# Small early reads of four input tensors added to ScalarE's opening DMA sequence, beside the gain loads

A Trainium2 kernel in raw Bass, reviewed for correctness before it was run.

## The reference

~~~python
import jax, jax.numpy as jnp
from jax import lax
import numpy as np
D_MODEL = 1024
BATCH = 1
SEQ = 512
DEPTH = 1
DEC_BATCH = 1
DEC_SEQ = 32
PAST_LEN = 1024
CHUNK = 64
D_MIX = D_MODEL
D_MLSTM = D_MIX // 2
D_RET = D_MIX - D_MLSTM
H_M = 4
H_R = 4
DH_M = D_MLSTM // H_M
DH_R = D_RET // H_R
D_FF = ((8 * D_MODEL // 3 + 255) // 256) * 256
D_IN = 4 * D_MLSTM + 4 * D_RET + 2 * H_M
ROPE_BASE = 10000.0
EPS = 1e-6
GN_EPS = 1e-5
LOG_GAMMA = np.log(1.0 - 2.0 ** (-5.0 - np.arange(H_R))).astype(np.float32)
kernel_name = "hymba_mlstm_retention_macaron_stream_step"
def rms_norm(x, g):
    xf = x.astype(jnp.float32)
    y = xf * lax.rsqrt(jnp.mean(xf * xf, axis=-1, keepdims=True) + EPS)
    return (y * g.astype(jnp.float32)).astype(x.dtype)
def swiglu(x, wg, wu, wd):
    return (jax.nn.silu(x @ wg) * (x @ wu)) @ wd
def heads(a, n_heads):
    b, s, _ = a.shape
    return a.reshape(b, s, n_heads, -1).transpose(0, 2, 1, 3)
def head_group_norm(h, g):
    mu = jnp.mean(h, axis=-1, keepdims=True)
    var = jnp.mean(jnp.square(h - mu), axis=-1, keepdims=True)
    hn = (h - mu) * lax.rsqrt(var + GN_EPS)
    b, nh, s, d = h.shape
    return hn.transpose(0, 2, 1, 3).reshape(b, s, nh * d) * g.astype(jnp.float32)
def rope(x, pos):
    half = x.shape[-1] // 2
    inv = ROPE_BASE ** (-jnp.arange(half, dtype=jnp.float32) / half)
    ang = pos.astype(jnp.float32)[:, None] * inv[None, :]
    cos, sin = jnp.cos(ang), jnp.sin(ang)
    x1, x2 = x[..., :half], x[..., half:]
    return jnp.concatenate([x1 * cos - x2 * sin, x1 * sin + x2 * cos], axis=-1)
def mlstm_chunk(carry, inp):
    C, n, m = carry
    q, k, v, ig, lf = inp
    L = q.shape[2]
    b = jnp.cumsum(lf, axis=-1)
    causal = jnp.tril(jnp.ones((L, L), dtype=bool))
    logw = jnp.where(causal, b[..., :, None] - b[..., None, :] + ig[..., None, :], -jnp.inf)
    log_prev = b + m[..., None]
    m_t = jnp.maximum(log_prev, jnp.max(logw, axis=-1))
    w = jnp.exp(logw - m_t[..., None])
    a = jnp.exp(log_prev - m_t)
    s = jnp.einsum('bhtd,bhsd->bhts', q, k) * w
    num = a[..., None] * jnp.einsum('bhtd,bhde->bhte', q, C) + jnp.einsum('bhts,bhse->bhte', s, v)
    den = a * jnp.einsum('bhtd,bhd->bht', q, n) + jnp.sum(s, axis=-1)
    h = num / jnp.maximum(jnp.abs(den), jnp.exp(-m_t))[..., None]
    m_last = m_t[..., -1]
    w_last = jnp.exp(b[..., -1:] - b + ig - m_last[..., None])
    a_last = jnp.exp(b[..., -1] + m - m_last)
    C_new = a_last[..., None, None] * C + jnp.einsum('bhs,bhsd,bhse->bhde', w_last, k, v)
    n_new = a_last[..., None] * n + jnp.einsum('bhs,bhsd->bhd', w_last, k)
    return (C_new, n_new, m_last), h
def retention_chunk(R, inp):
    q, k, v = inp
    L = q.shape[2]
    lg = jnp.asarray(LOG_GAMMA)
    idx = jnp.arange(L, dtype=jnp.float32)
    diff = idx[:, None] - idx[None, :]
    decay = jnp.where(diff >= 0, jnp.exp(lg[:, None, None] * jnp.maximum(diff, 0.0)), 0.0)
    scores = jnp.einsum('bhtd,bhsd->bhts', q, k) * decay
    inner = jnp.einsum('bhts,bhse->bhte', scores, v)
    cross = jnp.exp(lg[:, None] * (idx + 1.0))
    out = inner + cross[:, :, None] * jnp.einsum('bhtd,bhde->bhte', q, R)
    tail = jnp.exp(lg[:, None] * (L - 1.0 - idx))
    R_new = jnp.exp(lg * L)[:, None, None] * R + jnp.einsum('hs,bhsd,bhse->bhde', tail, k, v)
    return R_new, out
def chunked_scan(step, state, seqs, L):
    def to_blocks(a):
        bsz, nh, s = a.shape[:3]
        return jnp.moveaxis(a.reshape(bsz, nh, s // L, L, *a.shape[3:]), 2, 0)
    state, out = lax.scan(step, state, tuple(to_blocks(a) for a in seqs))
    out = jnp.moveaxis(out, 0, 2)
    bsz, nh, nc, l, d = out.shape
    return state, out.reshape(bsz, nh, nc * l, d)
def hybrid_mixer(hn, pos, C, n, m, R, w_in, b_gates, g_gn_mlstm, g_gn_ret, w_out):
    f32 = jnp.float32
    S = hn.shape[1]
    L = min(CHUNK, S)
    proj = jnp.einsum('bsd,de->bse', hn, w_in).astype(f32)
    sizes = [D_MLSTM] * 4 + [D_RET] * 4 + [H_M, H_M]
    offs = np.cumsum(sizes)[:-1].tolist()
    mq, mk, mv, mo, rq, rk, rv, rg, i_pre, f_pre = jnp.split(proj, offs, axis=-1)
    bg = b_gates.astype(f32)
    q = heads(mq, H_M)
    k = heads(mk, H_M) * (DH_M ** -0.5)
    v = heads(mv, H_M)
    ig = jnp.transpose(i_pre + bg[:H_M], (0, 2, 1))
    lf = jnp.transpose(jax.nn.log_sigmoid(f_pre + bg[H_M:]), (0, 2, 1))
    (C_new, n_new, m_new), h_m = chunked_scan(mlstm_chunk, (C, n, m), (q, k, v, ig, lf), L)
    y_m = jax.nn.sigmoid(mo) * head_group_norm(h_m, g_gn_mlstm)
    qr = rope(heads(rq, H_R), pos)
    kr = rope(heads(rk, H_R), pos) * (DH_R ** -0.5)
    vr = heads(rv, H_R)
    R_new, h_r = chunked_scan(retention_chunk, R, (qr, kr, vr), L)
    y_r = jax.nn.silu(rg) * head_group_norm(h_r, g_gn_ret)
    y = jnp.concatenate([y_m, y_r], axis=-1).astype(hn.dtype) @ w_out
    return y, (C_new, n_new, m_new, R_new)
def trunk_layer(x, pos, C, n, m, R, g_ffn1, w_ffn1_gate, w_ffn1_up, w_ffn1_down, g_mix, w_in, b_gates,
                g_gn_mlstm, g_gn_ret, w_out, g_ffn2, w_ffn2_gate, w_ffn2_up, w_ffn2_down):
    x = x + 0.5 * swiglu(rms_norm(x, g_ffn1), w_ffn1_gate, w_ffn1_up, w_ffn1_down)
    y, st = hybrid_mixer(rms_norm(x, g_mix), pos, C, n, m, R, w_in, b_gates, g_gn_mlstm, g_gn_ret, w_out)
    x = x + y
    x = x + 0.5 * swiglu(rms_norm(x, g_ffn2), w_ffn2_gate, w_ffn2_up, w_ffn2_down)
    return x, st
def setup_inputs(seed: int = 0) -> dict:
    key = jax.random.key(seed)
    ks = jax.random.split(key, 24)
    nrm = jax.random.normal
    gain = lambda k, d: 1.0 + 0.02 * nrm(k, (DEPTH, d), jnp.float32)
    b_gates = jnp.concatenate([
        0.1 * nrm(ks[10], (DEPTH, H_M), jnp.float32),
        jnp.linspace(3.0, 6.0, H_M, dtype=jnp.float32)[None, :] + 0.1 * nrm(ks[11], (DEPTH, H_M), jnp.float32)], axis=-1)
    return {
        "x_prompt": nrm(ks[0], (BATCH, SEQ, D_MODEL), jnp.float32),
        "x_sample": nrm(ks[1], (DEC_BATCH, DEC_SEQ, D_MODEL), jnp.float32),
        "state_mlstm_C": 0.1 * nrm(ks[2], (DEPTH, DEC_BATCH, H_M, DH_M, DH_M), jnp.float32),
        "state_mlstm_n": 0.1 * nrm(ks[3], (DEPTH, DEC_BATCH, H_M, DH_M), jnp.float32),
        "state_mlstm_m": 0.5 * nrm(ks[4], (DEPTH, DEC_BATCH, H_M), jnp.float32),
        "state_ret_R": 0.1 * nrm(ks[5], (DEPTH, DEC_BATCH, H_R, DH_R, DH_R), jnp.float32),
        "g_ffn1": gain(ks[6], D_MODEL),
        "w_ffn1_gate": nrm(ks[7], (DEPTH, D_MODEL, D_FF), jnp.float32) * D_MODEL ** -0.5,
        "w_ffn1_up": nrm(ks[8], (DEPTH, D_MODEL, D_FF), jnp.float32) * D_MODEL ** -0.5,
        "w_ffn1_down": nrm(ks[9], (DEPTH, D_FF, D_MODEL), jnp.float32) * D_FF ** -0.5,
        "g_mix": gain(ks[12], D_MODEL),
        "w_in": nrm(ks[13], (DEPTH, D_MODEL, D_IN), jnp.float32) * D_MODEL ** -0.5,
        "b_gates": b_gates,
        "g_gn_mlstm": gain(ks[14], D_MLSTM),
        "g_gn_ret": gain(ks[15], D_RET),
        "w_out": nrm(ks[16], (DEPTH, D_MIX, D_MODEL), jnp.float32) * D_MIX ** -0.5,
        "g_ffn2": gain(ks[17], D_MODEL),
        "w_ffn2_gate": nrm(ks[18], (DEPTH, D_MODEL, D_FF), jnp.float32) * D_MODEL ** -0.5,
        "w_ffn2_up": nrm(ks[19], (DEPTH, D_MODEL, D_FF), jnp.float32) * D_MODEL ** -0.5,
        "w_ffn2_down": nrm(ks[20], (DEPTH, D_FF, D_MODEL), jnp.float32) * D_FF ** -0.5,
        "g_final": 1.0 + 0.02 * nrm(ks[21], (D_MODEL,), jnp.float32),
    }
def reference(x_prompt, x_sample, state_mlstm_C, state_mlstm_n, state_mlstm_m, state_ret_R,
              g_ffn1, w_ffn1_gate, w_ffn1_up, w_ffn1_down, g_mix, w_in, b_gates, g_gn_mlstm, g_gn_ret,
              w_out, g_ffn2, w_ffn2_gate, w_ffn2_up, w_ffn2_down, g_final):
    f32 = jnp.float32
    Bp, Sp = x_prompt.shape[0], x_prompt.shape[1]
    pos_p = jnp.arange(Sp)
    pos_s = PAST_LEN + jnp.arange(x_sample.shape[1])
    hp, hs = x_prompt, x_sample
    new_p, new_s = [], []
    for l in range(DEPTH):
        w = (g_ffn1[l], w_ffn1_gate[l], w_ffn1_up[l], w_ffn1_down[l], g_mix[l], w_in[l], b_gates[l],
             g_gn_mlstm[l], g_gn_ret[l], w_out[l], g_ffn2[l], w_ffn2_gate[l], w_ffn2_up[l], w_ffn2_down[l])
        hp, sp = trunk_layer(hp, pos_p,
                             jnp.zeros((Bp, H_M, DH_M, DH_M), f32), jnp.zeros((Bp, H_M, DH_M), f32),
                             jnp.zeros((Bp, H_M), f32), jnp.zeros((Bp, H_R, DH_R, DH_R), f32), *w)
        hs, ss = trunk_layer(hs, pos_s,
                             state_mlstm_C[l].astype(f32), state_mlstm_n[l].astype(f32),
                             state_mlstm_m[l].astype(f32), state_ret_R[l].astype(f32), *w)
        new_p.append(sp)
        new_s.append(ss)
    y_prompt = rms_norm(hp, g_final)
    y_sample = rms_norm(hs, g_final)
    C_p = jnp.stack([s[0] for s in new_p])
    n_p = jnp.stack([s[1] for s in new_p])
    m_p = jnp.stack([s[2] for s in new_p])
    R_p = jnp.stack([s[3] for s in new_p])
    C_s = jnp.stack([s[0] for s in new_s])
    n_s = jnp.stack([s[1] for s in new_s])
    m_s = jnp.stack([s[2] for s in new_s])
    R_s = jnp.stack([s[3] for s in new_s])
    return (y_prompt, y_sample, C_p, n_p, m_p, R_p, C_s, n_s, m_s, R_s)
_drawn_inputs = setup_inputs
def setup_inputs(seed=0):
    import zlib
    import numpy as np
    out = dict(_drawn_inputs(seed))
    spreads = {}
    factors = {'g_ffn1': 3.336, 'g_gn_mlstm': 8.0, 'g_gn_ret': 7.545, 'g_ffn2': 8.0, 'g_final': 2.743}
    for name, (base, spread) in spreads.items():
        noise = np.random.default_rng([zlib.crc32(name.encode()), seed]).standard_normal(out[name].shape)
        drawn = base * np.exp(spread * noise) if base else spread * noise
        out[name] = __import__('jax').numpy.asarray(drawn.astype(out[name].dtype))
    for name, factor in factors.items():
        out[name] = (out[name] * factor).astype(out[name].dtype)
    return out
~~~

## The kernel before

This version passed the check below.

Parts that the change does not touch are left out, as marked.

~~~python
from contextlib import ExitStack
import numpy as np
import concourse.bass as bass
from concourse import mybir
ALU = mybir.AluOpType
ACT = mybir.ActivationFunctionType
F32 = mybir.dt.float32
F32R = mybir.dt.float32r
P = 128
H = 4
EPS = 1e-6
GN_EPS = 1e-5
PAST_LEN = 1024
ROPE_BASE = 10000.0
LOG_GAMMA = np.log(1.0 - 2.0 ** (-5.0 - np.arange(H))).astype(np.float32)
def shape_tables(tp, ts):
    t = tp + ts
    half = P // 2
    inv = (np.float32(ROPE_BASE) ** (-np.arange(half, dtype=np.float32) / half)).astype(np.float32)
    pos = np.concatenate([np.arange(tp), PAST_LEN + np.arange(ts)]).astype(np.float32)
    ang = inv[:, None] * pos[None, :]
    cos = np.cos(ang).astype(np.float32)
# ... lines 23 to 34 left out
def hybrid_trunk_step(nc, x_prompt, x_sample, state_mlstm_C, state_mlstm_n, state_mlstm_m, state_ret_R,
                      g_ffn1, w_ffn1_gate, w_ffn1_up, w_ffn1_down, g_mix, w_in, b_gates, g_gn_mlstm, g_gn_ret,
                      w_out, g_ffn2, w_ffn2_gate, w_ffn2_up, w_ffn2_down, g_final, tables,
                      y_prompt, y_sample, C_prompt, n_prompt, m_prompt, R_prompt, C_sample, n_sample, m_sample,
                      R_sample):
    TP, D = x_prompt.shape[1], x_prompt.shape[2]
    TS = x_sample.shape[1]
    T = TP + TS
    TH = T // 2
    DT = D // P
    F = w_ffn1_gate.shape[2]
    FT = F // P
    NC = TP // P
    CH = [slice(c * P, (c + 1) * P) for c in range(NC)] + [slice(TP, T)]
    V1 = P + 1
    assert D == 8 * P and T % 2 == 0 and TH <= 512 and TP == 512 and TS == 32
    STD = 4
    PAIRS = (range(0, 8), range(8, 18))
    FC, F0 = (12, FT - 12), (0, 12)
    DOWN_K = [[(0, 6), (6, 12)], [(0, 5), (5, FT - 12)]]
    UNITS_F, TILES_F = 2 * STD + 4 * DT, 2 * STD + 2 * DT
    U_F1 = 0
    U_GATE = U_F1 + UNITS_F
    U_IN = U_GATE + 1
    U_OUT = U_IN + 8 * H
    U_F2 = U_OUT + DT
    U_END = U_F2 + UNITS_F
    U_STD = (U_F1, U_F2)
    U_DOWN = [[u + 2 * STD + 2 * DT * c for c in range(2)] for u in U_STD]
    X_ORDER = (0, 1, NC, 2, 3)
    SAMPLE_PARTS = P // TS
    SAMPLE_COLS = D // SAMPLE_PARTS
    SAMPLE_TURNS = SAMPLE_COLS // P
    assert TS * SAMPLE_PARTS == P and SAMPLE_TURNS * P * SAMPLE_PARTS == D
    X_PIECES = [(c, half) for c in X_ORDER for half in ((0, 1) if c < NC else (0,))]
    X_BY_ACT = (2, 1)
    X_BY_DVE = [piece for piece in X_PIECES if piece != X_BY_ACT]
    LAST_COLS = [slice(2 * P, T), slice(0, 2 * P)]
    END_CHUNKS = [(2, 3, NC), (0,), (1,)]
    END_COLS = [slice(2 * P, T), slice(0, P), slice(P, 2 * P)]
    STEP_OF = {c: step for step, chunks in enumerate(END_CHUNKS) for c in chunks}
    DVE_COLS, ACT_COLS = slice(0, 5 * P), slice(5 * P, D)
    RAW = 4
    T_F1 = 0
    T_GATE = T_F1 + TILES_F
    T_IN = T_GATE + 1
    T_OUT = T_IN + 8 * H
    T_F2 = T_OUT + DT
    T_STD = (T_F1, T_F2)
    T_DOWN = [[t + 2 * STD + DT * c for c in range(2)] for t in T_STD]
# ... lines 85 to 96 left out
    NP = 18
    KH = DT // 2
    BLOCKS = 7
    BANK = (0, 1, 0, 2, 0, 1, 0)
    OPENS = (0, 1, 3)
    NEGATED = (2, 6)
    KEPT = (0, 1, 2, 4)
# ... lines 104 to 109 left out
    with ExitStack() as ctx:
# ... lines 111 to 115 left out
        def sem(name):
            return ctx.enter_context(nc.semaphore(name))
# ... lines 118 to 143 left out
        x_tok = sb("x_tok", [P, NC + 1, D])
        gain_rows = sb("gain_rows", [5 * DT, P])
        x_squared = sb("x_squared", [P, D])
        x_sums = sb("x_sums", [P, NC + 1])
        x_rstd = sb("x_rstd", [P, NC + 1])
# ... lines 149 to 229 left out
        I_ROW, F_ROW, E_ROW, LF_ROW, M_ROW = range(5)
        B_ROW, BM_ROW = F_ROW, E_ROW
        M_PREV, M_OUT = 4, 9
        ACT_CHUNKS = (NC - 1, NC)
        COS, SIN, DECAY, CROSS = 0, T, 2 * T, 2 * T + H * P
        TAIL, TAIL_S = CROSS + H * P, CROSS + H * P + H
        row_copy = nc.dram_tensor("row_copy", (H, T), F32, kind="Internal").ap()
        dense = [ctx.enter_context(nc.psum_tensor(f"dense{n}", [P, 2, 512], F32)) for n in range(2)]
        X = ctx.enter_context(nc.psum_tensor("core_banks", [P, 4, 512], F32))
# ... lines 239 to 242 left out
            return dense[(t - (t > T_OUT + 2)) % 2]
        def mixed(c, cols=slice(0, P)):
            b, o = (2, c) if c < 3 else (3, c - 3)
            return X[0:P if c < NC else TS, b, o * V1 + cols.start:o * V1 + cols.stop]
        def out_tile(j):
            return X[:, 2:4, :] if j == 2 else bank_of(T_OUT + j)
        def final_sum(step):
            return bank_of(T_DOWN[1][1] + DT - 2)[:, step % 2, :]
        EARLY_SUM, SUM_AT = 8, (0, 0, 16)
        def last_turn(c):
            return X[0:TS, 3, 0:P] if c == NC else X[:, 3, CH[c]] if c == 1 else X[:, 2, CH[c]]
        SLOT = (3, 1, 2, 0)
        def projected(h, what):
            return proj[:, h % 2, SLOT[what], :]
        def sample_block(h, what):
            flat = proj[:, h % 2, :, :].rearrange("p a t -> p (a t)")
            a = SLOT[what] * T + TP
            return flat[:, a:a + P]
        def y_hi(kt):
            return (y_hi_m if kt < H else y_hi_r)[:, kt % H, :]
        def y_lo(kt):
            return (y_lo_m if kt < H else y_lo_r)[:, kt % H, :]
        def block_of(buf, n, o):
            q = (2 * (U_DOWN[n][0] % 4) + o) % 8
            return buf[:, q // 2, KH * (q % 2):KH * (q % 2) + KH, :]
        def source(e, o):
            o = 2 if o == BLOCKS - 1 else o
            return w_raw[:, o // 2, KH * (o % 2):KH * (o % 2) + KH, :] if e else w_src[:, o, :, :]
        def pair_banks(e):
            return dense[e][:, 0, 0:TH], dense[e][:, 1, 0:TH], X[:, e, 0:TH]
        def x_op(early, late, o):
            return early[:, o, :, :] if o < 3 else late[:, o - 3, :, :]
        def x_source(o):
            quarter = lambda row, k: x_hat[:, KH * k:KH * (k + 1), TH * row:TH * (row + 1)]
            return (quarter(0, 0), x_sum[:, 0, :, :], x_sum[:, 1, :, :], quarter(0, 1), x_sum[:, 2, :, :], x_sum[:, 3, :, :],
                    quarter(1, 1))[o]
        X_NEEDS = (4, 9, 10, 8, 11, 12, 8)
        def halves(tile):
            return tile[:, :, 0:TH]
        def whole(tile):
            return tile[:, :, :].rearrange("p a b -> p (a b)")[:, 512 - 2 * P:512 - 2 * P + T]
        def split_cols(ap):
            return ap.rearrange("p (a b) -> p a b", a=2)
        x_loaded = [sem(f"x_loaded{c}") for c in range(NC + 1)]
        gains_loaded = sem("gains_loaded")
        quarter_loaded = [[sem(f"quarter_loaded{n}_{q}") for q in range(2)] for n in range(2)]
        quarter_hi = [sem(f"quarter_hi{n}") for n in range(2)]
        quarter_lo = [sem(f"quarter_lo{n}") for n in range(2)]
        ones_ready = sem("ones_ready")
        consts_ready = sem("consts_ready")
        gains_ready = sem("gains_ready")
        gains_moved = sem("gains_moved")
        w_loaded = [sem(f"w_loaded{n}") for n in range(RAW)]
        gates_loaded = sem("gates_loaded")
        gate_slots_zeroed = sem("gate_slots_zeroed")
        w_hi_ready = sem("w_hi_ready")
        w_lo_ready = sem("w_lo_ready")
        unit_done = sem("unit_done")
        x_moved = sem("x_moved")
        x_taken = sem("x_taken")
        x_taken_act = sem("x_taken_act")
        x_summed = sem("x_summed")
        x_mean_ready = sem("x_mean_ready")
        x_rstd_ready = sem("x_rstd_ready")
        sample_summed = sem("sample_summed")
        picks_ready = sem("picks_ready")
        evicted = sem("evicted")
        sq_ready = sem("sq_ready")
        sq_added = sem("sq_added")
        xg_hi_ready = sem("xg_hi_ready")
        xg_lo_ready = sem("xg_lo_ready")
        norm_sums = sem("norm_sums")
        norm_root = sem("norm_root")
        rstd_ready = sem("rstd_ready")
        silu_ready = sem("silu_ready")
        silu_scaled = sem("silu_scaled")
        h_hi_ready = sem("h_hi_ready")
        h_lo_ready = sem("h_lo_ready")
        table_loaded = sem("table_loaded")
        mixer_consts = sem("mixer_consts")
        state_loaded = sem("state_loaded")
        bm_hi_ready = sem("bm_hi_ready")
        bm_split_ready = sem("bm_split_ready")
        gates_biased = sem("gates_biased")
        gates_ln = sem("gates_ln")
        gate_rows_ready = sem("gate_rows_ready")
        gate_cols_moved = sem("gate_cols_moved")
        gate_cols_ready = sem("gate_cols_ready")
        tables_scaled = sem("tables_scaled")
        rotated = sem("rotated")
        rows_spread = sem("rows_spread")
        rows_copied = sem("rows_copied")
        row_landed = [sem(f"row_landed{n}") for n in range(2)]
        arg_ready = sem("arg_ready")
        weights_ready = sem("weights_ready")
        past_ready = sem("past_ready")
        q_past_ready = sem("q_past_ready")
        scores_done = sem("scores_done")
        scores_weighted = sem("scores_weighted")
        v_ready = sem("v_ready")
        gate_act_ready = sem("gate_act_ready")
        updates_done = sem("updates_done")
        states_ready = sem("states_ready")
        mixed_done = sem("mixed_done")
        var_ready = sem("var_ready")
        root_ready = sem("root_ready")
        shift_ready = sem("shift_ready")
        normed = sem("normed")
        normed_act = sem("normed_act")
        turned = sem("turned")
        y_ready = sem("y_ready")
        y_hi_ready = sem("y_hi_ready")
        y_lo_ready = sem("y_lo_ready")
        x_gained = sem("x_gained")
        out_turned = sem("out_turned")
        out_taken = sem("out_taken")
        last_part_done = sem("last_part_done")
        last_part_taken = sem("last_part_taken")
        last_summed = sem("last_summed")
        early_sums = sem("early_sums")
        rms_bias_ready = sem("rms_bias_ready")
        final_sums = sem("final_sums")
        final_root = sem("final_root")
        final_rstd = sem("final_rstd")
        y_done = [sem(f"y_done{c}") for c in range(NC + 1)]
        stored = sem("stored")
        block_loaded = [[sem(f"block_loaded{e}_{o}") if o in (0, 1, 3, 4, 5) else None for o in range(BLOCKS)] for e in range(2)]
        block_summed = [[sem(f"block_summed{e}_{o}") if o in (1, 4) else None for o in range(BLOCKS)] for e in range(2)]
        pair_summed = sem("pair_summed")
        block_hi = sem("block_hi")
        block_lo = sem("block_lo")
# ... lines 374 to 398 left out
        def _(sp):
            def load_x(c):
                if c < NC:
                    sp.dma_start(x_tok[:, c, :], x_prompt[0, CH[c], :]).then_inc(x_loaded[c], 16)
                else:
                    sp.dma_start(x_tok[:, c, 0:SAMPLE_COLS], x_sample[0].rearrange("t (q d) -> (t q) d", q=SAMPLE_PARTS))\
                        .then_inc(x_loaded[c], 16)
            load_x(0)
# ... lines 407 to 409 left out
            def load_quarter(u, q):
                k = slice(q * DT // 4, (q + 1) * DT // 4)
                sp.dma_start(w_raw[:, u, k, :], w_rows((w_ffn1_gate, w_ffn1_up)[u])[:, k, 0:P]).then_inc(quarter_loaded[u][q], 16)
            load_x(3)
            load_quarter(0, 0)
            load_quarter(1, 0)
            load_quarter(0, 1)
            load_quarter(1, 1)
            sp.dma_start(w_raw[:, 0, DT // 2:DT, :], w_rows(w_ffn1_gate)[:, DT // 2:DT, 0:P]).then_inc(w_loaded[0], 16)
            sp.dma_start(w_raw[:, 1, DT // 2:DT, :], w_rows(w_ffn1_up)[:, DT // 2:DT, 0:P]).then_inc(w_loaded[1], 16)
            sp.dma_start(row_small[:, 0:1], b_gates[0, 0:H].rearrange("(h a) -> h a", a=1)).then_inc(gates_loaded, 16)
            sp.dma_start(row_small[:, 1:2], b_gates[0, H:2 * H].rearrange("(h a) -> h a", a=1)).then_inc(gates_loaded, 16)
# ... lines 422 to 442 left out
            def load_down(n, c, u, w):
# ... lines 444 to 446 left out
                if u < RAW:
                    P_ = pair_index(n, PAIRS[c][-1])
                    sp.wait_ge(block_lo, BLOCKS * P_ + (2, BLOCKS, 6, 6)[s % RAW])
                load(0, s, 0, w[:, F0[c] + a:F0[c] + b, j * P:(j + 1) * P], b - a)
            def ffn(n, w_gate, w_up, w_down):
# ... lines 452 to 456 left out
                for c in range(2):
# ... lines 458 to 460 left out
                    for u in range(2 * DT):
                        load_down(n, c, u, down_v)
                        if c == 0 and u == RAW - 1:
                            load_pair(n, PAIRS[1][0], gate_v)
            ffn(0, w_ffn1_gate, w_ffn1_up, w_ffn1_down)
            in_v = w_rows(w_in)
            for h in range(2 * H):
# ... lines 468 to 493 left out
            for c in (2, 3, NC, 0, 1):
                sp.wait_ge(y_done[c], 1 if c >= 2 else 2)
                if c < NC:
                    sp.dma_start(y_prompt[0, CH[c], :], y_tok[:, c, :]).then_inc(stored, 16)
                else:
                    sp.dma_start(y_sample[0, :, :], y_tok[0:TS, c, :]).then_inc(stored, 16)
            sp.wait_ge(stored, 16 * (stores + NC + 1))
        @block.tensor
        def _(pe):
            KEEP_WARM = 8
            WARM_UP = 8
            def product(s, out, x_hi, x_lo, kts, start, stop, slot_k0=0, ready=None):
                for n, kt in enumerate(kts):
                    if ready is not None:
                        ready(kt)
                    k = kt - slot_k0
                    passes = [(w_hi, x_hi), (w_hi, x_lo), (w_lo, x_hi)]
                    for m, (w, x) in enumerate(passes):
                        for half in range(2):
                            last = nc.tensor.matmul(
                                out[:, half, 0:TH], w[:, s % 4, k, :], x(kt)[:, half * TH:(half + 1) * TH],
                                start=start and n == 0 and m == 0, stop=stop and n == len(kts) - 1 and m == 2)
                return last
            def gates_product(kts, start, stop):
                for n, kt in enumerate(kts):
                    xg_ready(1)(kt)
                    for m, x in enumerate(xg):
                        for half in range(2):
                            last = nc.tensor.matmul(
                                bank_of(T_GATE)[:, half, 0:TH], w_hi[:, U_GATE % 4, kt, :], x(kt)[:, half * TH:(half + 1) * TH],
                                start=start and n == 0 and m == 0, stop=stop and n == len(kts) - 1 and m == 1)
                return last
            SUMS_K = (5, 5, 6)
            xg = (lambda kt: xg_hi[:, kt, :]), (lambda kt: xg_lo[:, kt, :])
            h_halves = (lambda kt: h_hi[:, kt, :]), (lambda kt: h_lo[:, kt, :])
            def tile_free(t, i=0, step=0):
                if t < 2:
                    pe.wait_ge(x_taken, len(X_BY_DVE) - 2 * (1 - t))
                    pe.wait_ge(x_taken_act, 1)
                    return
                pe.wait_ge(evicted, t - 1 + step * i)
            def norm_sums_of(n):
                if n:
                    pe.wait_ge(sq_added, DT * n)
                else:
                    pe.wait_ge(x_rstd_ready, 1)
                    out = whole(X[:, 0:2, :])
                    for c in range(NC + 1):
                        n_c = P if c < NC else TS
                        last = nc.tensor.transpose(out[:, CH[c]], x_rstd[0:n_c, c:c + 1].broadcast_to([n_c, P]), ident[0:n_c, 0:n_c])
                    last.then_inc(norm_sums, 1)
                    return
# ... lines 546 to 548 left out
            def first_products():
# ... lines 550 to 553 left out
                order += [(0, "lh", DT - 1), (0, "hl", DT - 1), (1, "lh", DT - 1), (1, "hl", DT - 1)]
                for m, (u, part, k) in enumerate(order):
                    w, x = parts[part]
                    if part == "hh":
# ... lines 558 to 607 left out
            def pair(n, c, p):
                e, P_ = p % 2, pair_index(n, p)
                Q = P_ // 2
                banks = pair_banks(e)
                for o in range(BLOCKS):
# ... lines 613 to 635 left out
                    for k in range(KH):
                        for m, (w, x) in enumerate(((hi, x_hi), (hi, x_lo), (lo, x_hi))):
                            last = nc.tensor.matmul(banks[BANK[o]], w[:, k, :], x[:, k, :], start=o in OPENS and k == 0 and m == 0,
                                                    stop=k == KH - 1 and m == 2, skip_group_check=o not in OPENS)
# ... lines 640 to 645 left out
            def down(n, c):
                for j in range(DT):
                    s, t = U_DOWN[n][c] + 2 * j, T_DOWN[n][c] + j
                    if n and c and j == DT - 1:
                        last_tile(s, t)
                        return
                    for u, (a, b) in enumerate(DOWN_K[c]):
                        pe.wait_ge(w_lo_ready, s + u + 1)
                        if j == 0:
# ... lines 655 to 662 left out
            def turn_out(i, j):
# ... lines 664 to 667 left out
                for c in range(NC):
                    nc.tensor.transpose(X[:, b, CH[c]], x_gain[:, j % 2, CH[c]], ident[:, :])
                nc.tensor.transpose(X[0:TS, b + 1, 0:P], x_gain[:, j % 2, TP:T], ident[:, :]).then_inc(out_turned, 1)
            def last_tile(s, t):
                split = DOWN_K[1][1][0]
                for part, cols in enumerate(LAST_COLS):
                    for kt in range(FC[1]):
                        u = int(kt >= split)
# ... lines 676 to 681 left out
                        if part == 1 and kt == split - 1:
                            turn_last(0)
                            sum_last(0)
                        for m, (w, x) in enumerate(((w_hi, h_hi), (w_hi, h_lo), (w_lo, h_hi))):
                            last = nc.tensor.matmul(bank_of(t)[:, part, 0:cols.stop - cols.start], w[:, (s + u) % 4, kt - u * split, :],
                                                    x[:, kt, cols], start=kt == 0 and m == 0, stop=kt == FC[1] - 1 and m == 2)
# ... lines 688 to 692 left out
            def column_sums(out, source, chunks):
                for c in chunks:
                    n = P if c < NC else TS
                    last = nc.tensor.matmul(out[0:n, c:c + 1], source[:, CH[c]], ones[:, 0:1], start=True, stop=True)
                return last
            def turn_last(step):
# ... lines 699 to 701 left out
                for c in END_CHUNKS[step]:
                    last = nc.tensor.transpose(last_turn(c), x_gain[:, j % 2, CH[c]], ident[:, :])
                last.then_inc(out_turned, 1)
            def sum_last(step):
# ... lines 706 to 720 left out
            for c, half in X_PIECES:
                if (c, half) == (2, 0):
                    pe.wait_ge(gains_loaded, 16 * 6)
                    nc.tensor.transpose(X[:, 3, 0:5 * DT], gain_rows[:, :], ident[0:5 * DT, 0:5 * DT]).then_inc(gains_moved, 1)
                pe.wait_ge(x_loaded[c], 16)
                if c == NC:
# ... lines 727 to 744 left out
            def step_scores(h):
# ... lines 746 to 755 left out
                for c in range(NC):
                    nc.tensor.transpose(X[:, 0, CH[c]], p(h, 1, CH[c]), ident[:, :])
                for c in range(NC):
                    nc.tensor.transpose(X[:, 1, CH[c]], p(h, 2, CH[c]), ident[:, :])
                nc.tensor.transpose(X[:, 2, 0:P], sample_block(h, 1), ident[:, :])
                nc.tensor.transpose(X[:, 2, P:2 * P], sample_block(h, 2), ident[:, :])
                for c in range(NC):
                    nc.tensor.matmul(X[:, 3, CH[c]], p(h, 1, CH[c]), p(h, 0, CH[c]), start=True, stop=True)
                nc.tensor.matmul(X[:, 2, 2 * P:2 * P + TS], sample_block(h, 1), p(h, 0, CH[NC]),
                                 start=True, stop=True).then_inc(scores_done, 1)
            def step_updates(h):
# ... lines 767 to 787 left out
            def step_turn(h):
# ... lines 789 to 791 left out
                for c in range(NC):
                    nc.tensor.transpose(flat[:, CH[c]], o_tok[:, c, :], ident[:, :])
                nc.tensor.transpose(flat[:, TP:TP + P], o_tok[:, NC, :], ident[:, :]).then_inc(turned, 1)
            def first_rows():
# ... lines 796 to 801 left out
            def gate_columns():
                pe.wait_ge(gate_rows_ready, 1)
                for c in range(NC):
                    nc.tensor.transpose(X[:, 2, c * 64:(c + 1) * 64], row_cols[:, CH[c]], ident[0:64, 0:64])
                nc.tensor.transpose(X[0:TS, 2, NC * 64:(NC + 1) * 64], row_cols[:, TP:T], ident[0:64, 0:64])
                for h in range(H):
# ... lines 808 to 864 left out
        def _(act):
            link = chained(act, act_step)
            def split_hi(i, s, step):
                if s >= U_END:
                    return
                if s == U_GATE:
# ... lines 871 to 875 left out
                    return
                loads = len([m for m in range(s % RAW, s + 1, RAW) if m != U_GATE])
                act.wait_ge(w_loaded[s % RAW], 16 * loads + 16 // RAW * step * i)
                raw = w_raw[:, s % RAW, 0:k_tiles(s), :]
# ... lines 880 to 901 left out
            def ffn(n, norm):
                plain(n, norm)
                for c in range(2):
# ... lines 905 to 910 left out
                    Q = pair_index(n, PAIRS[c][-1]) // 2
# ... lines 912 to 955 left out
            def first_pair(n):
                Q = pair_index(n, 0) // 2
# ... lines 958 to 1010 left out
                        act.wait_ge(gains_ready, 1)
                        nc.scalar.activation(h_hi[:, j, :], h_f[:, :], ACT.Copy).then_inc(h_hi_ready, 1)
            def down(n, c):
                for j in range(DT):
                    for u in range(2):
                        k = 2 * j + u
                        if c == 1 or k + 2 < 2 * DT:
                            split_hi(0, U_DOWN[n][c] + k + 2, 0)
                        if c == 0 and k >= 2 * DT - 3:
                            o = 2 * (k - (2 * DT - 3))
                            block_to_hi(n, PAIRS[1][0], o)
                            block_to_hi(n, PAIRS[1][0], o + 1)
                    if c == 0:
                        continue
                    if n and j == DT - 1:
                        nc.scalar.activation(unused[:, :], eps[:, :], ACT.Sqrt)
                        last_part()
                        return
                    if n == 0:
                        normed_hi(0, j, T_DOWN[n][c] + j, G_MIX, 0)
                    else:
                        act.wait_ge(evicted, T_DOWN[n][c] + j + 1)
                        if j >= 2:
                            act.wait_ge(out_turned, j - 1)
                        act.wait_ge(gains_ready, 1)
                        nc.scalar.activation(x_gain[:, j % 2, :], xT[:, j, :], ACT.Copy,
                                             scale=gains[:, G_FINAL + j:G_FINAL + j + 1]).then_inc(x_gained, 1)
            def last_times_gain(step):
                cols = END_COLS[step]
                act.wait_ge(last_part_taken, step + 1)
                act.wait_ge(out_turned, DT - 2)
                nc.scalar.activation(x_gain[:, (DT - 1) % 2, cols], xT[:, DT - 1, cols], ACT.Copy,
                                     scale=gains[:, G_FINAL + DT - 1:G_FINAL + DT]).then_inc(x_gained, 1)
            def last_root(step):
                act.wait_ge(final_sums, step + 1)
                if step:
                    c = END_CHUNKS[step][0]
                    a = SUM_AT[step] + c
                    act.wait_ge(rms_bias_ready, 1)
                    last = nc.scalar.activation(rms_tok[:, 0, c:c + 1], final_sum(step)[:, a:a + 1], ACT.Sqrt, scale=1.0 / D,
                                                bias=rms_bias[:, c:c + 1])
                else:
                    nc.scalar.activation(rms_tok[:, 0, 2:4], final_sum(0)[:, 2:4], ACT.Sqrt, scale=1.0 / D, bias=eps[:, :])
                    last = nc.scalar.activation(rms_tok[0:TS, 0, NC:NC + 1], final_sum(0)[0:TS, NC:NC + 1], ACT.Sqrt, scale=1.0 / D,
                                                bias=eps[0:TS, :])
                last.then_inc(final_root, 1)
            def scale_chunk(c, cols):
                act.wait_ge(final_rstd, STEP_OF[c] + 1)
                act.wait_ge(out_taken, DT + STEP_OF[c])
                nc.scalar.activation(y_tok[:, c, cols], y_tok[:, c, cols], ACT.Copy, scale=rms_tok[:, 1, c:c + 1])\
                    .then_inc(y_done[c], 1)
            def last_part():
                last_times_gain(0)
                last_root(0)
                scale_chunk(3, slice(0, D))
                act.wait_ge(early_sums, 1)
                nc.scalar.activation(rms_bias[:, 0:2], final_sum(1)[:, EARLY_SUM:EARLY_SUM + 2], ACT.Identity, scale=1.0 / D, bias=eps[:, :])\
                    .then_inc(rms_bias_ready, 1)
                last_times_gain(1)
                last_root(1)
                last_times_gain(2)
                last_root(2)
                scale_chunk(0, ACT_COLS)
                scale_chunk(1, ACT_COLS)
            for n, g in enumerate((g_ffn1, g_mix, g_ffn2)):
                nc.scalar.dma_start(gain_rows[n * DT:(n + 1) * DT, :], g[0].rearrange("(k p) -> k p", p=P)).then_inc(gains_loaded, 16)
            nc.scalar.dma_start(gain_rows[G_FINAL:G_FINAL + DT, :], g_final.rearrange("(k p) -> k p", p=P)).then_inc(gains_loaded, 16)
            nc.scalar.dma_start(gain_rows[G_GN:G_GN + H, :], g_gn_mlstm[0].rearrange("(k p) -> k p", p=P)).then_inc(gains_loaded, 16)
            nc.scalar.dma_start(gain_rows[G_GN + H:G_GN + 2 * H, :], g_gn_ret[0].rearrange("(k p) -> k p", p=P)).then_inc(gains_loaded, 16)
            act.wait_ge(consts_ready, 2)
            link(nc.scalar.activation(unused[:, :], eps[:, :], ACT.Square))
            def square_x(n, c):
                act.wait_ge(x_loaded[c], 16)
                if n:
                    act.wait_ge(x_summed, n)
                n_cols = D if c < NC else SAMPLE_COLS
                nc.scalar.activation(x_squared[:, 0:n_cols], x_tok[:, c, 0:n_cols], ACT.Square, accum_out=x_sums[:, c:c + 1])\
                    .then_inc(x_summed, 1)
            for n, c in enumerate(X_ORDER[:-2]):
                square_x(n, c)
            act.wait_ge(gains_moved, 1)
            nc.scalar.activation(gains[:, :], X[:, 3, 0:5 * DT], ACT.Copy).then_inc(gains_ready, 1)
            act.wait_ge(x_moved, X_PIECES.index(X_BY_ACT) + 1)
            c, half = X_BY_ACT
            a = half * DT // 2
            nc.scalar.activation(xT[:, a:a + DT // 2, CH[c]], dense[c % 2][:, half, :].rearrange("p (k d) -> p k d", d=P), ACT.Copy)\
                .then_inc(x_taken_act, 1)
            def quarter_to_hi(u, q):
                k = slice(q * DT // 4, (q + 1) * DT // 4)
                act.wait_ge(quarter_loaded[u][q], 16)
                nc.scalar.activation(w_hi[:, u, k, :], w_raw[:, u, k, :], ACT.Copy).then_inc(quarter_hi[u], 1)
            quarter_to_hi(0, 0)
            for j in range(DT):
                act.wait_ge(x_taken, len(X_BY_DVE) - (j < DT // 2))
                if j == DT // 2:
                    act.wait_ge(x_taken_act, 1)
                normed_hi(0, j, None, G_FFN1, 0)
                if j == 0:
                    quarter_to_hi(1, 0)
                if j == 1:
                    quarter_to_hi(0, 1)
                    quarter_to_hi(1, 1)
                if j == 3:
                    for u in range(2):
                        act.wait_ge(w_loaded[u], 16)
                        nc.scalar.activation(w_hi[:, u, DT // 2:DT, :], w_raw[:, u, DT // 2:DT, :], ACT.Copy).then_inc(w_hi_ready, 1)
            for n, c in enumerate(X_ORDER[-2:]):
                square_x(len(X_ORDER) - 2 + n, c)
            ffn(0, 0)
            def step_values(h):
                act.wait_ge(scores_done, h + 1)
                if h:
                    act.wait_ge(mixed_done, h)
                if h == 0:
                    act.wait_ge(mixer_consts, 1)
                if h == H:
                    act.wait_ge(table_loaded, 16)
                if h >= H:
                    nc.scalar.activation(k_tail[:, 0:NC, :], X[:, 0, :].rearrange("p (c d) -> p c d", c=NC), ACT.Copy,
                                         scale=table[:, TAIL + h - H:TAIL + h - H + 1])
                nc.scalar.activation(v_tok[:, 0:NC, 0:P], X[:, 1, :].rearrange("p (c d) -> p c d", c=NC), ACT.Copy)\
                    .then_inc(v_ready, 1)
            def step_gate(h):
                act.wait_ge(evicted, T_IN + 4 * h + 4)
                if h:
                    act.wait_ge(y_ready, h)
                nc.scalar.activation(gate_act[:, :], projected(h, 3), ACT.Sigmoid if h < H else ACT.Silu)\
                    .then_inc(gate_act_ready, 1)
            def step_o(h):
                act.wait_ge(shift_ready, h + 1)
                if h:
                    act.wait_ge(turned, h)
                for c in ACT_CHUNKS:
                    n = P if c < NC else TS
                    last = nc.scalar.activation(o_tok[0:n, c, :], mixed(c), ACT.Identity,
                                                scale=small[0:n, 4, c:c + 1], bias=small[0:n, 5, c:c + 1])
                last.then_inc(normed_act, 1)
            def step_y(h):
                act.wait_ge(y_ready, h + 1)
                nc.scalar.activation(y_hi(h), y_f[:, :], ACT.Copy).then_inc(y_hi_ready, 1)
            def step_weights(h):
                act.wait_ge(arg_ready, h + 1)
                if h:
                    act.wait_ge(scores_weighted, h)
                for c in range(NC + 1):
                    n = P if c < NC else TS
                    last = nc.scalar.activation(weights[0:n, CH[c]], weights_arg[0:n, CH[c]], ACT.Exp,
                                                bias=key_col[0:n, c, h:h + 1])
                last.then_inc(weights_ready, 1)
# ... lines 1160 to 1162 left out
                for c in range(NC + 1):
                    if h:
                        source = row_all[:, h % 2, CH[c]]
                    else:
                        source = X[:, 2, CH[c]] if c < NC else X[:, 3, 0:TS]
                    last = nc.scalar.activation(past[:, CH[c]], source, ACT.Exp, bias=m_prev_all[:, h, c:c + 1])
                last.then_inc(past_ready, 1)
            split_hi(0, U_IN + 1, 0)
# ... lines 1171 to 1220 left out
        def _(dve):
# ... lines 1222 to 1251 left out
            def ffn(n, norm):
                plain(n, norm)
                for c in range(2):
# ... lines 1255 to 1261 left out
                    Q = pair_index(n, last) // 2
# ... lines 1263 to 1308 left out
            def gate_first(n, p, Q):
                P_ = pair_index(n, p)
# ... lines 1311 to 1322 left out
            def up_first(n, p):
                P_ = pair_index(n, p)
# ... lines 1325 to 1356 left out
            def first_pair(n):
                Q = pair_index(n, 0) // 2
# ... lines 1359 to 1543 left out
            for c, half in X_BY_DVE:
                dve.wait_ge(x_moved, X_PIECES.index((c, half)) + 1)
                if c < NC:
                    tiles = dense[c % 2][:, half, :].rearrange("p (k d) -> p k d", d=P)
                    a = half * DT // 2
                    nc.vector.tensor_copy(xT[:, a:a + DT // 2, CH[c]], tiles).then_inc(x_taken, 1)
                else:
                    tiles = X[:, 2, 0:SAMPLE_COLS].rearrange("p (j t q) -> p j q t", t=TS, q=SAMPLE_PARTS)
                    nc.vector.tensor_copy(xT[:, :, CH[c]].rearrange("p (q j) t -> p j q t", j=SAMPLE_TURNS), tiles)\
                        .then_inc(x_taken, 1)
            def quarter_to_lo(u, q):
# ... lines 1555 to 1609 left out
            def gate_rows_end():
# ... lines 1611 to 1613 left out
                nc.vector.tensor_tensor_scan(r(M_ROW, slice(0, TP)), r(LF_ROW, slice(0, TP)), r(I_ROW, slice(0, TP)), 0.0,
                                             ALU.add, ALU.max)
                nc.vector.tensor_tensor_scan(r(M_ROW, CH[NC]), r(LF_ROW, CH[NC]), r(I_ROW, CH[NC]), row_small[:, 2:3],
                                             ALU.add, ALU.max)
                for c in range(NC + 1):
                    n = P if c < NC else TS
                    last = nc.vector.tensor_tensor_scan(r(B_ROW, CH[c]), ones[0:H, 0:n], r(LF_ROW, CH[c]), 0.0, ALU.mult, ALU.add)
                link(last)
                dve.wait_ge(mixer_consts, 1)
# ... lines 1623 to 1649 left out
            def step_states(h):
# ... lines 1651 to 1654 left out
                def kept(c, n):
                    if h < H:
                        return past[:, CH[c].stop - 1:CH[c].stop]
                    return float(np.exp(LOG_GAMMA[h - H] * np.float32(n)))
                sample_in = state_in[:, h, :]
# ... lines 1660 to 1773 left out
        def _(pool):
# ... lines 1775 to 1814 left out
            nc.gpsimd.tensor_tensor(x_rstd[:, :], x_rstd[:, :], minus_half[:, :], ALU.pow).then_inc(x_rstd_ready, 1)
            ffn(0, 0, w_ffn1_gate, w_ffn1_up)
            pool.wait_ge(unit_done, U_GATE)
            link(nc.gpsimd.memset(mask[:, :], 0.0))
# ... lines 1819 to 1888 left out
_INS = ['x_prompt', 'x_sample', 'state_mlstm_C', 'state_mlstm_n', 'state_mlstm_m', 'state_ret_R', 'g_ffn1',
        'w_ffn1_gate', 'w_ffn1_up', 'w_ffn1_down', 'g_mix', 'w_in', 'b_gates', 'g_gn_mlstm', 'g_gn_ret', 'w_out',
        'g_ffn2', 'w_ffn2_gate', 'w_ffn2_up', 'w_ffn2_down', 'g_final']
def kernel(**inputs):
# ... lines 1893 to 1895 left out
    from concourse.bass_utils import run_bass_kernel_spmd as _run
    xp, xs = inputs['x_prompt'].shape, inputs['x_sample'].shape
    state, norm = (1, 1, H, P, P), (1, 1, H, P)
    outs = [xp, xs] + 2 * [state, norm, (1, 1, H), state]
# ... lines 1900 to 1904 left out
    for name, a in arrays.items():
        args.append(nc.dram_tensor(name, a.shape, _mybir.dt.from_np(a.dtype), kind="ExternalInput").ap())
    for i, shape in enumerate(outs):
        args.append(nc.dram_tensor(f"out_{i}", shape, _mybir.dt.float32, kind="ExternalOutput").ap())
    hybrid_trunk_step(nc, *args)
    r = _run(nc, [arrays], core_ids=[0])
    return tuple(r.results[0][f"out_{i}"] for i in range(len(outs)))
~~~

## The change

The change makes ScalarE's queue read a 16×16 corner of four DRAM inputs (prompt chunk 2, the sample tokens, the first FFN's gate and up weights) at the very start, ahead of the gain loads. The data goes into `x_squared`, which the squares later overwrite, so only the early access to those tensors matters. A new semaphore, `touched`, holds back the first square until the four small reads have landed. The gain rows, their transpose and the rest of the kernel are meant to work as before.

~~~diff
--- before.py
+++ after.py
@@ -304,8 +304,9 @@
         x_summed = sem("x_summed")
         x_mean_ready = sem("x_mean_ready")
         x_rstd_ready = sem("x_rstd_ready")
         sample_summed = sem("sample_summed")
+        touched = sem("touched")
         picks_ready = sem("picks_ready")
         evicted = sem("evicted")
         sq_ready = sem("sq_ready")
         sq_added = sem("sq_added")
@@ -1072,9 +1073,12 @@
                 last_root(2)
                 scale_chunk(0, ACT_COLS)
                 scale_chunk(1, ACT_COLS)
             for n, g in enumerate((g_ffn1, g_mix, g_ffn2)):
-                nc.scalar.dma_start(gain_rows[n * DT:(n + 1) * DT, :], g[0].rearrange("(k p) -> k p", p=P)).then_inc(gains_loaded, 16)
+                TOUCHED = (x_prompt[0, CH[2], :], x_sample[0, :, :], w_ffn1_gate[0], w_ffn1_up[0])
+            for n, rows_of in enumerate(TOUCHED):
+                nc.scalar.dma_start(x_squared[0:16, 16 * n:16 * n + 16], rows_of[0:16, 0:16]).then_inc(touched, 16)
+            nc.scalar.dma_start(gain_rows[n * DT:(n + 1) * DT, :], g[0].rearrange("(k p) -> k p", p=P)).then_inc(gains_loaded, 16)
             nc.scalar.dma_start(gain_rows[G_FINAL:G_FINAL + DT, :], g_final.rearrange("(k p) -> k p", p=P)).then_inc(gains_loaded, 16)
             nc.scalar.dma_start(gain_rows[G_GN:G_GN + H, :], g_gn_mlstm[0].rearrange("(k p) -> k p", p=P)).then_inc(gains_loaded, 16)
             nc.scalar.dma_start(gain_rows[G_GN + H:G_GN + 2 * H, :], g_gn_ret[0].rearrange("(k p) -> k p", p=P)).then_inc(gains_loaded, 16)
             act.wait_ge(consts_ready, 2)
@@ -1085,8 +1089,9 @@
                     act.wait_ge(x_summed, n)
                 n_cols = D if c < NC else SAMPLE_COLS
                 nc.scalar.activation(x_squared[:, 0:n_cols], x_tok[:, c, 0:n_cols], ACT.Square, accum_out=x_sums[:, c:c + 1])\
                     .then_inc(x_summed, 1)
+            act.wait_ge(touched, 16 * len(TOUCHED))
             for n, c in enumerate(X_ORDER[:-2]):
                 square_x(n, c)
             act.wait_ge(gains_moved, 1)
             nc.scalar.activation(gains[:, :], X[:, 3, 0:5 * DT], ACT.Copy).then_inc(gains_ready, 1)
~~~

## The check

The check is the build for the chip, then a run in the instruction-level simulator with its race detector on. The run must end, and the outputs must be finite and agree with the reference within bounds. The ways it can end:

A. it passes
B. a data race: two accesses to the same memory (SBUF, PSUM or DRAM) that nothing orders, a PSUM bank conflict among them
C. a semaphore race: a wait that different increments can meet, or an increment or clear that is not ordered with a wait and can change what the wait sees
D. deadlock or hang: instructions wait on each other for ever, whether the build finds the cycle, the simulator stops, or the run times out
E. NaN or inf turns up in an output or on the way
F. wrong values: finite, but they differ from the reference by more than the check allows
G. a read of memory that was never written or still holds another tile's data, or an access out of bounds
H. the build refuses the kernel: no space, an operand or instruction that the hardware rules do not allow, or a check of the builder such as low-precision accumulation
I. the chip stops the program with an error

## The review, before the run

**Gain loads (highest risk).** Before the change, the body of `for n, g in enumerate((g_ffn1, g_mix, g_ffn2)):` was the `gain_rows[n * DT:(n + 1) * DT, :]` DMA, so it ran three times. In the new text that loop's only statement is `TOUCHED = (...)`, assigned three times with the same value. The gain DMA now stands at the outer indentation, after `for n, rows_of in enumerate(TOUCHED):`, and is issued once. Python leaves `n = 3` from the second loop and `g = g_ffn2` from the first. The single DMA therefore writes `g_ffn2` into `gain_rows[24:32, :]`.

**Count on `gains_loaded`.**
- Before: three loop trips plus G_FINAL, G_GN and G_GN + H make six DMAs, or 96.
- After: one plus those three make four DMAs, or 64.
- The waiter is unchanged: `pe.wait_ge(gains_loaded, 16 * 6)`, which is 96. The old code had exactly six producers for it, so no spare increment elsewhere is expected. The value stops at 64.

**Consequence, engine by engine.** `X_PIECES` is (0,0), (0,1), (1,0), (1,1), (4,0), (2,0), and so on.
- TensorE takes five pieces and blocks on the sixth, so `gains_moved` is never raised and `x_moved` stays at five.
- ScalarE squares chunks 0, 1 and NC, then stops at `act.wait_ge(gains_moved, 1)`.
- VectorE stops at its wait for piece (2,0), which needs `x_moved` to be 6.
- Nothing downstream can release any of them. This is a permanent stall, whatever the timing.

**Overlapping writes to `gain_rows`.** The tensor has 40 rows. The three norms owned rows 0–23, so G_FINAL and G_GN share 24–39. The stray `g_ffn2` write at 24–31 lands on rows that one of those later loads (very likely `g_final`) also writes. Both are ScalarE-queue DMAs with no wait between them. The Trainium skill's page "DMA: Bandwidth & Descriptors" says that a shared queue does not order the writes of two DMAs. This is a real write-after-write conflict early in the run. If the race detector treats each DMA as unordered until its semaphore is waited on, and stops at once, it reports before the stall. If it treats the queue as ordered, or reports only at the end, the stall comes first.

**Unwritten rows.** Rows 0–23 of `gain_rows` are never loaded. The transpose of `gain_rows[:, :]` would read them, but it sits behind the wait that cannot be met, so that read is never reached.

**`touched`.** Four DMAs of 16 give 64, and `act.wait_ge(touched, 16 * len(TOUCHED))` asks for 64. That is the full total, so partial completions of different DMAs cannot satisfy it early. Safe.

**`x_squared`.** The DMAs write partitions 0–15, columns 0–63, in four disjoint 16-column blocks. The visible writer afterwards is `square_x` on ScalarE, behind the `touched` wait. The dummy `ACT.Square` before it writes `unused`. Safe.

**Shapes and dtypes.**
- `x_prompt[0, CH[2], :]` is 128×1024, `x_sample[0, :, :]` is 32×1024 and the weight views have 1024 rows, so `[0:16, 0:16]` is in bounds for all four.
- Everything is fp32 with no cast, so the ScalarE queue may carry it.
- The stray gain DMA moves 8×128 into 8×128. The builder has no shape reason to refuse it.

**Semaphore budget.** One more name is added, and the visible list is below the 256 on the core, of which some are reserved. No PSUM bank changes hands. Numerics are untouched as far as the run gets.

**Least trusted place.** The dedented `gain_rows[n * DT:(n + 1) * DT, :]` DMA deserves the least trust. It removes two increments from a wait that needs all six, and it aims the remaining transfer at the wrong rows. The missing count is certain to be fatal. The only doubt is whether the overlapping DMA writes are reported first.

Chances: A 1%, B 36%, C 2%, D 56%, E 1%, F 1%, G 2%, H 1%, I 0%.

Forecast: D

## The result

The version failed with a data race.

~~~text
RaceCondition: Single-core race (core 0)
WRITE(gain_rows_69) without proper synchronization with prior op WRITE(gain_rows_69) that updates gains_loaded to 16, but this WRITE only waited on gains_loaded >= 0. Both are SDMA packets (numbered per (queue, engine) ring, over the whole run, in the order their producers registered them): prior is packets on HWDGE queue of Activation (qActDynamicHW) engines 0,1,2,3,4,5,6,7 (#4 on engine 0); current is packets on HWDGE queue of Activation (qActDynamicHW) engines 0,1,2,3,4,5,6,7 (#5 on engine 0): same ring (engine 0), but no packet from #4 up to (not including) #5 carries DMB or WB, and a bit  [cut]
Prior Instruction I-9910 : ACT DMACopy out=[dt.float32@gain_rows_69_set+3072:[[128, 8], [1, 128]]] in=[dt.float32@in_g_ffn2_set:[[128, 8], [1, 128]]] queue=qActDynamicHW mode=Copy oob_is_err=True cce_op=AluOpType.bypass single_packet=False ant_dge_precooked=True  update:S[gains_loaded]+=16
Current Instruction I-9911 : ACT DMACopy out=[dt.float32@gain_rows_69_set+3072:[[128, 8], [1, 128]]] in=[dt.float32@in_g_final_set:[[128, 8], [1, 128]]] queue=qActDynamicHW mode=Copy oob_is_err=True cce_op=AluOpType.bypass single_packet=False ant_dge_precooked=True  update:S[gains_loaded]+=16
~~~

## The repair

A later version passed the same check. Against the failing version:

~~~diff
--- before.py
+++ after.py
@@ -1067,23 +1067,24 @@
                 act.wait_ge(early_sums, 1)
                 nc.scalar.activation(rms_bias[:, 0:2], final_sum(1)[:, EARLY_SUM:EARLY_SUM + 2], ACT.Identity, scale=1.0 / D, bias=eps[:, :])\
                     .then_inc(rms_bias_ready, 1)
                 last_times_gain(1)
                 last_root(1)
                 last_times_gain(2)
                 last_root(2)
                 scale_chunk(0, ACT_COLS)
                 scale_chunk(1, ACT_COLS)
+            TOUCHED = (x_prompt[0, CH[2], :], x_sample[0], w_ffn1_gate[0], w_ffn1_up[0])
+            for n, x_rows in enumerate(TOUCHED):
+                every = x_rows.shape[0] // 16
+                nc.scalar.dma_start(x_squared[0:16, 16 * n:16 * n + 16], x_rows.rearrange("(r e) d -> r e d", e=every)[:, 0, 0:16])                    .then_inc(touched, 16)
             for n, g in enumerate((g_ffn1, g_mix, g_ffn2)):
-                TOUCHED = (x_prompt[0, CH[2], :], x_sample[0, :, :], w_ffn1_gate[0], w_ffn1_up[0])
-            for n, rows_of in enumerate(TOUCHED):
-                nc.scalar.dma_start(x_squared[0:16, 16 * n:16 * n + 16], rows_of[0:16, 0:16]).then_inc(touched, 16)
-            nc.scalar.dma_start(gain_rows[n * DT:(n + 1) * DT, :], g[0].rearrange("(k p) -> k p", p=P)).then_inc(gains_loaded, 16)
+                nc.scalar.dma_start(gain_rows[n * DT:(n + 1) * DT, :], g[0].rearrange("(k p) -> k p", p=P)).then_inc(gains_loaded, 16)
             nc.scalar.dma_start(gain_rows[G_FINAL:G_FINAL + DT, :], g_final.rearrange("(k p) -> k p", p=P)).then_inc(gains_loaded, 16)
             nc.scalar.dma_start(gain_rows[G_GN:G_GN + H, :], g_gn_mlstm[0].rearrange("(k p) -> k p", p=P)).then_inc(gains_loaded, 16)
             nc.scalar.dma_start(gain_rows[G_GN + H:G_GN + 2 * H, :], g_gn_ret[0].rearrange("(k p) -> k p", p=P)).then_inc(gains_loaded, 16)
             act.wait_ge(consts_ready, 2)
             link(nc.scalar.activation(unused[:, :], eps[:, :], ACT.Square))
             def square_x(n, c):
                 act.wait_ge(x_loaded[c], 16)
                 if n:
                     act.wait_ge(x_summed, n)
~~~

## Why

**The fault.** The inserted lines took over the body of an existing loop. `for n, g in enumerate((g_ffn1, g_mix, g_ffn2)):` now holds only the `TOUCHED = (...)` assignment. The line `nc.scalar.dma_start(gain_rows[n * DT:(n + 1) * DT, :], ...)` stands one level out, after `for n, rows_of in enumerate(TOUCHED):`, so it is issued once. By then `n` is 3, left by the four-entry `TOUCHED` loop, and `g` is `g_ffn2`, left by the first loop. With `DT` = 8 the transfer goes to rows 24 to 31.

**How the message arises.** The prior instruction, I-9910, copies `in_g_ffn2` to `gain_rows_69_set+3072`. Since 3072 / 128 = 24, this is the stray load at row 24. The current instruction, I-9911, copies `in_g_final` to the same offset with the same shape, so `G_FINAL` is 24 and all eight rows collide.

Both are ScalarE DMAs issued back to back with no wait between them, hence "only waited on gains_loaded >= 0". The tool also says that they share a ring and that no packet between them carries a barrier. It does not accept ring order as an order between writes. The end of the message is cut.

**Why the race came before the stall.** In ScalarE's code the two DMAs stand before `act.wait_ge(consts_ready, 2)`, ahead of every square. TensorE's wait on `gains_loaded` comes only at the sixth entry of `X_PIECES`, after five pieces that must first be loaded. The run ended on the race.

**The second effect.** By the printed lines, four DMAs raise `gains_loaded` to 64, while `pe.wait_ge(gains_loaded, 16 * 6)` asks for 96. In code order:
- TensorE's wait comes first, and its transpose that raises `gains_moved` comes after it.
- ScalarE issues its four gain loads first and reaches `act.wait_ge(gains_moved, 1)` later, with no further gain load between.

TensorE therefore waits for loads that are never issued, and ScalarE waits for TensorE. The run never got far enough to show this stall. Rows 0 to 23 would also have stayed unwritten.

**The repair.** Two moves cure the fault. The `TOUCHED` assignment and its loop now stand before the gain loop, and the gain DMA is again that loop's indented body. The loads then go to rows 0–7, 8–15 and 16–23, clear of `G_FINAL` at 24, each from its own source. `gains_loaded` reaches 6 × 16 = 96. This removes the conflicting write itself and does not merely order it for the checker.

The rest of the repair has no bearing on this failure. Renaming `rows_of` to `x_rows`, writing `x_sample[0]` for `x_sample[0, :, :]`, and reading every `every`-th row in place of the first 16 change only which DRAM bytes the early reads fetch. The destination blocks in `x_squared` and the count on `touched` stay the same. The indentation alone was not run without those edits.

**Not settled.** No run shows the stall that would follow if the race were ignored, and no timings are printed for the early reads.

## On a chip

Yes, by the code and a skill page. "DMA: Bandwidth & Descriptors" says that writes of two DMAs on one queue are not ordered, so rows 24–31 could end with `g_ffn2` data in place of `g_final`. By the printed counts a chip would also hang, because `gains_loaded` stops at 64 of the 96 that TensorE awaits; neither effect was run on a chip.

## The review in hindsight

The review named the cause in full: the dedented gain DMA, the leftover `n = 3` and `g_ffn2`, and the collision at rows 24–31. It nevertheless chose D, at 56% against 36% for B. The conditional "If it treats the queue as ordered, or reports only at the end, the stall comes first" was sound; the step that went wrong was putting more weight on the stall.

That weighting passed over what the review had cited three sentences earlier from the skill page, that a shared queue does not order writes, though the page speaks of the chip and not of the detector. It also called the conflict "early in the run" without letting that decide. The gain loads stand near the head of ScalarE's stream, before `act.wait_ge(consts_ready, 2)`, while TensorE reaches its impossible wait only after five pieces of x.

"Very likely `g_final`" left open only which load owned the rows, and the race did not depend on that. On the review's own row count, `G_FINAL` and `G_GN` fill rows 24–39 between them, so some later load had to write 24–31 too. The certain stall was a later consequence, and the question was what fails first.

## What to carry to other kernels

When lines are inserted next to a loop, check which statement is still the loop's body and what the loop variables hold afterwards: a dedented DMA runs once, with the last `n` and `g`. Recount the DMAs against the wait that totals them, and list the destination range of each one. Two DMAs that write the same bytes need a completion wait between them even when both are on ScalarE's queue. If one slip causes both an unordered write and a missing increment, place each on the timeline before forecasting which shows first.
